# A change to a kernel

A Trainium2 kernel in raw Bass. Each change is traced through the code before it is run; then its result is given, and at the end why.

## The inputs

From the reference program:

~~~python
D_MODEL = 1024
BATCH = 1
SEQ = 256
DEPTH = 1
CHUNK = 64
N_META = 16
Q_BLOCK = 128
HEAD_DIM = 64
ROPE_DIM = HEAD_DIM // 4
ROPE_THETA = 500000.0
SB_HEADS = 8
DSA_HEADS = 8
KV_LATENT = 128
NOPE_DIM = HEAD_DIM - ROPE_DIM
IDX_HEADS = 8
IDX_DIM = 64
TOPK_MAX = 256
N_GROUPS = 4
EXP_PER_GROUP = 8
N_EXPERTS = N_GROUPS * EXP_PER_GROUP
TOP_E = 2
D_EXPERT = 512
EXPERT_BLOCK = 128
NORM_EPS = 1e-6
SB_W = SB_HEADS * HEAD_DIM
DSA_W = DSA_HEADS * HEAD_DIM
SPLITS = (SB_W, SB_W, SB_W, DSA_W, KV_LATENT, ROPE_DIM, IDX_HEADS * IDX_DIM, IDX_DIM, IDX_HEADS, D_MODEL, D_MODEL)
IN_WIDTH = 3 * SB_W + DSA_W + KV_LATENT + ROPE_DIM + IDX_HEADS * IDX_DIM + IDX_DIM + IDX_HEADS + 2 * D_MODEL
DEPTH_2 = 2
PAD = Q_BLOCK - N_META
N_A_LAYERS = DEPTH_2 // 2
N_B_LAYERS = DEPTH_2 - N_A_LAYERS
RMS_EPS = 1e-6
GN_EPS = 1e-5
ROPE_THETA_2 = 10000.0
MASK_VALUE = -1e30
RET_HEADS = 4
RET_QK_DIM = D_MODEL // RET_HEADS
RET_V_DIM = 2 * D_MODEL // RET_HEADS
MLA_HEADS = 8
def setup_inputs(seed=0):
    out = dict(first_inputs(seed))
    for name, value in second_inputs(seed + 1).items():
        if name != "x":
            out[name + "_2"] = value
    return out
def setup_inputs(seed=0):
    import zlib
    import numpy as np
    out = dict(_drawn_inputs(seed))
    spreads = {}
    factors = {'norm_ffn_g': 2.832,
     'b_group': 8.0,
     'b_router': 6.598,
     'norm_mix_g_2': 4.588,
     'norm_ffn_g_2': 4.977,
     'ret_gn_g_2': 8.0,
     'mla_norm_kv_g_2': 8.0,
     'mla_kv_a_norm_g_2': 8.0,
     'mla_q_a_norm_g_2': 8.0,
     'final_g_2': 2.786}
    for name, (base, spread) in spreads.items():
        noise = np.random.default_rng([zlib.crc32(name.encode()), seed]).standard_normal(out[name].shape)
        drawn = base * np.exp(spread * noise) if base else spread * noise
        out[name] = __import__('jax').numpy.asarray(drawn.astype(out[name].dtype))
    for name, factor in factors.items():
        out[name] = (out[name] * factor).astype(out[name].dtype)
    return out
~~~

## The kernel

This version passes the check below. Parts that the changes do not touch are left out, as marked.

~~~python
from contextlib import ExitStack
import numpy as np
import concourse.bass as bass
from concourse import mybir
F32 = mybir.dt.float32
F32R = mybir.dt.float32r
I32 = mybir.dt.int32
ALU = mybir.AluOpType
ACT = mybir.ActivationFunctionType
AX = mybir.AxisListType
P = 128
D = 1024
META = 16
SEQ = 256
T = META + SEQ
CHUNK = 64
KB = D // P
# ... lines 18 to 21 left out
NG, EPG = 4, 8
NE = NG * EPG
# ... lines 24 to 28 left out
ITEMS = NE + OVER
# ... lines 30 to 55 left out
FIRST_SLAB = {}
for _n, (_name, _b) in enumerate(SLABS):
    FIRST_SLAB.setdefault(_name, _n)
N_FIRST = FIRST_SLAB["ret_qk"]
# ... lines 60 to 102 left out
def program(nc, a, out):
# ... lines 104 to 108 left out
    WH = [place(f"wh{i}", [4096], base0 + 49152 + 16384 * i, F32R) for i in range(2)]
    WL = [place(f"wl{i}", [4096], base0 + 81920 + 16384 * i, F32R) for i in range(2)]
    RAWX = place("raw_x", [4096], base0 + 81920 + 16384)
# ... lines 112 to 117 left out
    H, ident, ones, rot, cosw, sinw, gains, rs = fixed.values()
# ... lines 119 to 123 left out
    def wl_of(n):
        return WL[n % 2] if n < N_FIRST else WL[(n + 1) % 2]
    def region(name, shape, off, dt=F32):
        assert R0 + off + 4 * int(np.prod(shape)) <= top, (name, R0 + off + 4 * int(np.prod(shape)) - top)
        return place(name, shape, R0 + off, dt)
    XPT += [region("expert_w6", [4096], 0), place("expert_w7", [4096], base0 + 98304),
            region("expert_w8", [4096], 55680)]
    B = 4 * T
    UH = region("UH", [KB, T], 0, F32R)
    UL = region("UL", [KB, T], 8 * B, F32R)
# ... lines 134 to 178 left out
    PERM = region("PERM", [NT, 2 * WIN], 17280)
# ... lines 180 to 187 left out
    DIAG = region("DIAG", [NT, 4, P], 29056)
# ... lines 189 to 201 left out
    TBL = region("TBL", [ITEMS + 1], ro, I32)
# ... lines 203 to 213 left out
    ST = [region(f"ST{i}", [3, T], 3264 * i) for i in range(2)]
    RO = [region("RO_even", [4, T], 6528), region("RO_odd", [4, T], 17408)]
    RSQ = [region("RSQ_even", [4, T], 10880), region("RSQ_odd", [4, T], 26112)]
    GRS = region("GRS", [T], 15232)
    RHI = region("RHI", [16, T], 59392, F32R)
    RLO = [region(f"RLO{h}", [4, T], 34816 + 6144 * h, F32R) for h in range(RH)]
# ... lines 220 to 230 stand in the diff
    NSQ = region("NSQ", [2, T], 77632)
    NACC = region("NACC", [T], 79808)
    ACC = region("ACC", [T], 80896)
    ACCQ = region("ACCQ", [T], 76544)
    RQS = region("RQS", [T], 82752)
    TH = region("TH", [FB, T], 17408, F32R)
# ... lines 237 to 263 left out
    with ExitStack() as ctx:
        def sem(name):
            return ctx.enter_context(nc.semaphore(name))
        PS = ctx.enter_context(nc.psum_tensor("PS", [P, 8, 512], F32))
        raw_full = [sem(f"raw_full{i}") for i in range(3)]
        raw_first = [sem(f"raw_first{i}") for i in range(4)]
        hi_first, lo_first, rs_first, in_scaled = sem("hi_first"), sem("lo_first"), sem("rs_first"), sem("in_scaled")
        hi_done = sem("hi_done")
        lo_done = sem("lo_done")
        unit_done = sem("unit_done")
        freed = {"act": sem("freed_act"), "dve": sem("freed_dve")}
        act_step, dve_step, pool_step = sem("act_step"), sem("dve_step"), sem("pool_step")
        const_in, norm_in, h_in, h_in2, sb_in, bnd_in, dsa_in, moe_in, tab2_in, meta2_in, mla_in = (
            sem(x) for x in ("const_in", "norm_in", "h_in", "h_in2", "sb_in", "bnd_in", "dsa_in", "moe_in", "tab2_in", "meta2_in", "mla_in"))
        dec_in = [sem(f"dec_in{i}") for i in range(3)]
        sq_done, ssq_done, var_done, std_done, nrm_done, nhi_done, nlo_done = (
            sem(x) for x in ("sq_done", "ssq_done", "var_done", "std_done", "nrm_done", "nhi_done", "nlo_done"))
        rot_mm, rot_free, rot_done = sem("rot_mm"), sem("rot_free"), sem("rot_done")
        tt_mm, tt_done = sem("tt_mm"), sem("tt_done")
        gb_sig, sb_neg, sb_z, sb_l, sb_sp, sb_x, sb_e, sb_y, sb_yh, sb_yd = (
            sem(x) for x in ("gb_sig", "sb_neg", "sb_z", "sb_l", "sb_sp", "sb_x", "sb_e", "sb_y", "sb_yh", "sb_yd"))
        ix_mm, ix_relu, ix_used, ix_neg = sem("ix_mm"), sem("ix_relu"), sem("ix_used"), sem("ix_neg")
        kv_mm, kv_done, yb_mm, yb_done = sem("kv_mm"), sem("kv_done"), sem("yb_mm"), sem("yb_done")
        at_l, at_m, at_b, at_e, at_p, at_t, at_ca = (
            sem(x) for x in ("at_l", "at_m", "at_b", "at_e", "at_p", "at_t", "at_ca"))
        z_done, z_hi, z_lo = sem("z_done"), sem("z_hi"), sem("z_lo")
        rt_exp, rt_gd, rt_m = sem("rt_exp"), sem("rt_gd"), sem("rt_m")
        perm_done, tbl_done, ka_zero, diag_done = (
            sem(x) for x in ("perm_done", "tbl_done", "ka_zero", "diag_done"))
        xp_full = [sem(f"xp_full{i}") for i in range(9)]
        xd_done, xw_done, xh_done, xs_done, xt_done, xhid_done, xtr_done, xht_done, xy_done, xye_done, gt_done, xc_done = (
            sem(x) for x in ("xd_done", "xw_done", "xh_done", "xs_done", "xt_done", "xhid_done", "xtr_done",
                             "xht_done", "xy_done", "xye_done", "gt_done", "xc_done"))
        moe_hidden, moe_out, perm_half, dst_done, gt_half, slot_done = (
            sem(x) for x in ("moe_hidden", "moe_out", "perm_half", "dst_done", "gt_half", "slot_done"))
        rank_done, rank_free, rows_done, rows_read, xd_half, xw_half = (
            sem(x) for x in ("rank_done", "rank_free", "rows_done", "rows_read", "xd_half", "xw_half"))
# ... lines 301 to 307 stand in the diff
        rlo_last = sem("rlo_last")
        hi_piece, lo_piece = sem("hi_piece"), sem("lo_piece")
        acc_done, rs_done, col_mm, col_done, msq_done, xm_done, g2_done, h_new, f_gate, gate_t, hg_done = (
            sem(x) for x in ("acc_done", "rs_done", "col_mm", "col_done", "msq_done", "xm_done", "g2_done",
                             "h_new", "f_gate", "gate_t", "hg_done"))
        out_done = [sem(f"out_done{i}") for i in range(2)]
        f_sig, f_hi, f_lo = (sem(x) for x in ("f_sig", "f_hi", "f_lo"))
        stored = sem("stored")
# ... lines 316 to 320 left out
        def sbank(s):
            return PS[:, 4 + s, :]
# ... lines 323 to 329 left out
        def _(sp):
            def load(dst, src, s):
                sp.dma_start(dst, src).then_inc(s, 16)
            def slab(n):
                if n >= 3:
                    sp.wait_ge(lo_done, n - 2)
                if FIRST_SLAB["ret_v"] <= n - 3 < FIRST_SLAB["ret_gate"]:
                    sp.wait_ge(unit_done, UNIT0["rv"] + 3 * (n - 3 - FIRST_SLAB["ret_v"]) + 1)
                name, blocks = SLABS[n]
                load(raw(n)[:, 0:blocks * P], a[name][n - FIRST_SLAB[name]], raw_full[n % 3])
# ... lines 340 to 345 left out
            load(ones[:], a["c_ones"], norm_in)
            slab(1)
# ... lines 348 to 351 left out
            slab(2)
# ... lines 353 to 355 left out
            for n in range(3, 11):
                slab(n)
            sp.wait_ge(rot_done, 10)
            load(BND[:], a["bound"], bnd_in)
            sp.wait_ge(unit_done, SLAB_UNITS[9])
# ... lines 361 to 363 left out
            slab(12)
            sp.wait_ge(sb_yd, PAIRS)
            slab(11)
            sp.wait_ge(yb_mm, 4)
            slab(13)
# ... lines 369 to 371 left out
            sp.wait_ge(unit_done, UNIT0["wo"])
            for name in ("RB", "DESC", "utri", "THR", "IOTA", "WRT", "EBASE", "SLOT"):
                load(small[name][:], a["m_" + name], moe_in)
            sp.wait_ge(lo_done, 12)
            load(XPT[2][:], a["w2"][1], xp_full[2])
            sp.wait_ge(lo_done, 13)
            load(XPT[0][:], a["w13"][1, 0], xp_full[0])
            sp.wait_ge(lo_done, 14)
            load(XPT[1][:], a["w13"][1, 1], xp_full[1])
            sp.wait_ge(unit_done, UNIT0["wo"] + 4)
            load(XPT[3][:], a["w13"][0, 0], xp_full[3])
            load(XPT[5][:], a["w2"][0], xp_full[5])
            sp.wait_ge(unit_done, UNIT0["wo"] + 8)
            load(XPT[4][:], a["w13"][0, 1], xp_full[4])
            sp.wait_ge(nrm_done, 8)
            load(H[:, :, 0:META], a["meta2"], meta2_in)
            load(XPT[6][:], a["w13"][2, 0], xp_full[6])
            load(XPT[7][:], a["w13"][2, 1], xp_full[7])
            sp.wait_ge(ssq_done, 2)
            load(XPT[8][:], a["w2"][2], xp_full[8])
            for e in (3, 4):
                s = e % 2
                sp.wait_ge(xh_done, e - 2)
# ... lines 395 to 400 stand in the diff
                for s in (1, 0):
                    e = sp.value_load(TBL[0:1, bass.ds(i + (2 - s), 1)], min_val=0, max_val=NE - 1)
                    sp.wait_ge(xh_done, i + (1 - s))
                    expert(e, s)
                    sp.wait_ge(xy_done, i + (1 - s))
                    load(XPT[3 * s + 2][:], a["w2"][e], xp_full[3 * s + 2])
            e = sp.value_load(TBL[0:1, bass.ds(items - 1, 1)], min_val=0, max_val=NE - 1)
            sp.wait_ge(xht_done, items)
# ... lines 409 to 422 stand in the diff
            decay(1)
            ahead = FIRST_SLAB["ret_o"] + 2
            for n in range(FIRST_SLAB["ret_gate"] + 1, ahead):
                slab(n)
            sp.wait_ge(gate_t, 16)
            decay(2)
            sp.wait_ge(st_done, 3)
            decay(3)
            for n in range(ahead, FIRST_SLAB["kv_c"]):
                slab(n)
# ... lines 433 to 435 left out
            for n in range(FIRST_SLAB["kv_c"], len(SLABS)):
                slab(n)
            for half in range(2):
                k = slice(4 * half, 4 * half + 4)
                sp.wait_ge(out_done[half], 4)
                load(out[:, k, :], OUT[:, k, META:], stored)
            sp.wait_ge(stored, 32)
        @block.tensor
        def _(pe):
# ... lines 445 to 448 left out
            def product(g, n, at_, nk, xh, xl, ready={}, c0=0):
                bank_free(g)
                wh, wl = WH[n % 2], wl_of(n)
                for k in range(nk):
# ... lines 453 to 455 left out
                    for j, (w, x) in enumerate(((wh, xh), (wh, xl), (wl, xh))):
# ... lines 457 to 459 left out
            def slab_ready(n):
                pe.wait_ge(lo_done, n + 1)
            def token_major(g, n, nk, width, col, xh, xl, t0):
                bank_free(g)
                for k in range(nk):
                    c = k * width + col
                    for j, (x, w) in enumerate(((xh, WH[n % 2]), (xl, WH[n % 2]), (xh, wl_of(n)))):
# ... lines 467 to 469 left out
            def token_tail(g, n):
                bank_free(g)
                for k in range(KB):
                    j = k % 4
                    mm = pe.matmul(PS[32 * j:32 * j + 32, g % 4, 0:512], XT[:, k, :], raw(n)[:, 512 * k:512 * k + 512],
# ... lines 475 to 482 left out
            def products_as_split(g, count, n, nk, xh, xl, parts, c0=0, before=lambda k: None):
                for u in range(count):
                    bank_free(g + u)
                wh, wl = WH[n % 2], wl_of(n)
# ... lines 487 to 498 left out
            def total(count, acc, bank, c0=0):
                pe.wait_ge(acc_done, count)
                pe.matmul(bank[:, c0:T], ones[:], acc[:, c0:], start=True, stop=True).then_inc(ssq_done, 1)
# ... lines 502 to 516 left out
            for u in range(4):
# ... lines 518 to 523 left out
                if u == 2:
                    pe.wait_ge(norm_in, 16)
                    pe.wait_ge(sq_first, KB - 1)
                    pe.matmul(sbank(0)[:, 0:T], ones[:], UMA[:], start=True, stop=True).then_inc(ssq_done, 1)
# ... lines 528 to 727 left out
            def routed(k):
# ... lines 729 to 742 left out
                pe.wait_ge(sq_done, summed[0])
# ... lines 744 to 750 left out
            for n in (12, 13):
                if n == 12:
                    slab_ready(n)
                for u in range(4):
                    m = 4 * (n - 12) + u
                    if 4 <= m < 7:
                        pe.wait_ge(lo_piece, 9 + u + 1)
# ... lines 758 to 833 left out
            def hidden(i, s, first=False):
                x, loads = buffers(i, s)
                pe.wait_ge(xht_done, i + (s + 1))
                for half in range(2):
                    if first and half == 1:
                        pe.wait_ge(xw_done, 2)
                    pe.wait_ge(xp_full[3 * x + half], loads)
# ... lines 841 to 847 left out
                mm.then_inc(xh_done, 1)
# ... lines 849 to 852 left out
            def outputs(i, s):
                pe.wait_ge(xht_done, i + (s + 3))
                pe.wait_ge(xye_done, i + (s + 2))
                x, loads = buffers(i, s)
                pe.wait_ge(xp_full[3 * x + 2], loads)
# ... lines 858 to 863 left out
            def combine(i, s):
                pe.wait_ge(xye_done, i + (s + 3))
# ... lines 866 to 872 left out
            items = pe.value_load(TBL[0:1, ITEMS:ITEMS + 1], min_val=NE // 2, max_val=ITEMS // 2) * 2
# ... lines 874 to 883 left out
            pe.nop().then_inc(unit_done, 1)
# ... lines 885 to 898 left out
                outputs(i, 0)
                turned(i, 1)
                combine(i, 0)
                outputs(i, 1)
                combine(i, 1)
            expert_pair(2)
# ... lines 905 to 925 stand in the diff
                                           start=(k == 0 and j == 0), stop=(k == KB - 1 and j == 2))
                        if k == KB - 1:
                            mm.then_inc(unit_done, 1)
            def both_norms(k):
                pe.wait_ge(sq_done, 16 + k + 1)
                mm = pe.matmul(sbank(0)[:, META:T], G2[:, k, :], SQ3[:, k, META:], start=(k == 0), stop=(k == KB - 1))
                if k == KB - 1:
                    mm.then_inc(ssq_done, 1)
            pe.wait_ge(g2_done, 2)
# ... lines 935 to 958 stand in the diff
            for h in range(RH):
                slab_ready(n + h)
                if h == 0:
                    pe.wait_ge(xt_done, 1)
                token_tail(UNIT0["rv"] + 3 * h, n + h)
                for j, t0 in enumerate(TOK3[:2]):
                    token_major(UNIT0["rv"] + 3 * h + 1 + j, n + h, KB, 512, 0, *UT, t0)
            n = FIRST_SLAB["ret_gate"]
            def ret_scores(h):
                for j, (c, mk) in enumerate(KEY_COLS):
# ... lines 969 to 972 left out
                    if j == 2:
                        pe.wait_ge(rke_done, h + 1)
# ... lines 975 to 979 left out
            for h in range(4):
                slab_ready(n + h)
                if h == 3:
                    pe.wait_ge(rqk_done, 8)
# ... lines 984 to 987 left out
            def ret_out(k0, k1):
                g, n = UNIT0["rwo"], FIRST_SLAB["ret_o"]
                if k0 == 0:
                    slab_ready(n)
                    for u in range(2):
                        bank_free(g + u)
                for k in range(k0, k1):
# ... lines 995 to 999 left out
                    for u in range(2):
                        c = (16 * u + k) * P
                        for j, (w, x) in enumerate(((WH[n % 2], RHI[:, k, :]), (WH[n % 2], RLO[k // 4][:, k % 4, :]),
                                                    (wl_of(n), RHI[:, k, :]))):
# ... lines 1004 to 1205 left out
            pe.wait_ge(acc_done, 49)
            pe.matmul(sbank(0)[:, META:T], ones[:], NACC[:, META:], start=True, stop=False)
            pe.wait_ge(sq_done, 16 + 50)
            pe.matmul(sbank(0)[:, META:T], ones[:], NSQ[:, 1, META:], start=False, stop=True).then_inc(ssq_done, 1)
        @block.scalar
        def _(act):
            steps = [0]
            def link(ins):
                steps[0] += 1
                ins.then_inc(act_step, 1)
                act.wait_ge(act_step, steps[0])
            def loads(n):
                return 16 * (n // 3 + (1 if n % 3 else 0))
            def hi(n):
                act.wait_ge(raw_full[n % 3], loads(n))
                if n >= 2:
                    act.wait_ge(unit_done, SLAB_UNITS[n - 2])
                w = SLABS[n][1] * P
                act.activation(WH[n % 2][:, 0:w], raw(n)[:, 0:w], ACT.Copy).then_inc(hi_done, 1)
# ... lines 1225 to 1228 left out
            def hi_part(n, q):
                if q == 0:
                    act.wait_ge(raw_full[n % 3], loads(n))
                    act.wait_ge(unit_done, SLAB_UNITS[n - 2])
                w = SLABS[n][1] * P // 4
                c = slice(w * q, w * q + w)
                act.activation(WH[n % 2][:, c], raw(n)[:, c], ACT.Copy)\
                    .then_inc(hi_piece if q < 3 else hi_done, 1)
            def squares(dst, src, nb=1):
                act.activation(dst, src, ACT.Square).then_inc(sq_done, nb)
# ... lines 1239 to 1248 left out
            def scaled(dst, src, gain, k, c0=0):
                c = GAINS[gain] + k
                act.activation(dst, src, ACT.Copy, scale=gains[:, c:c + 1]).then_inc(nhi_done, 1)
            ring = [0]
            def ring_square(src, c0=0):
                j = ring[0]
                ring[0] += 1
                if j >= 2:
                    act.wait_ge(acc_done, 8 + j - 1)
                act.activation(NSQ[:, j % 2, c0:], src, ACT.Square).then_inc(sq_done, 1)
            def hi_of_first(n, q):
                c = slice(1024 * q, 1024 * q + 1024)
                act.activation(WH[n][:, c], RAW[n][:, c], ACT.Copy).then_inc(hi_first if q < 3 else hi_done, 1)
# ... lines 1262 to 1271 left out
            act.wait_ge(raw_full[1], loads(1))
# ... lines 1273 to 1282 left out
            act.activation(RCOL[:], sbank(3)[:, 0:4], ACT.Copy).then_inc(col_done, 1)
# ... lines 1284 to 1307 left out
            act.activation(SBNEG[:], SBM[:], ACT.Copy).then_inc(sb_neg, 1)
            act.activation(IDR[:], ident[:], ACT.Copy).then_inc(sb_neg, 1)
# ... lines 1310 to 1316 left out
            act.activation(WI[:], sbank(2)[:, 0:16].rearrange("p (t h) -> p t h", h=8), ACT.Copy).then_inc(tt_done, 1)
# ... lines 1318 to 1336 left out
            def sb_high(p):
                act.wait_ge(sb_y, p + 1)
                act.activation(YAH[:, p, META:], PS[:, p % 2, META:T], ACT.Copy).then_inc(sb_yh, 1)
            def expanded_keys(p, count):
                act.wait_ge(kv_mm, count)
                act.activation(KH[:, p, :], sbank(p)[:, 0:T], ACT.Copy).then_inc(kv_done, 1)
            def expanded_values(j, count):
                m = DSA_KEYS[j][1]
                act.wait_ge(kv_mm, count)
                act.activation(VH[0:m, j, :], value_bank(j)[0:m, :], ACT.Copy).then_inc(kv_done, 1)
            act.wait_ge(lo_done, 9)
# ... lines 1348 to 1368 left out
            act.wait_ge(lo_done, 11)
# ... lines 1370 to 1388 left out
            for i, (h, t) in enumerate(DSA_STEPS):
# ... lines 1390 to 1399 left out
                act.activation(pt[0:16, (3 + t) * P:(4 + t) * P], b[0:16, 2 * P:3 * P], ACT.Copy).then_inc(at_ca, 1)
# ... lines 1401 to 1405 left out
            for q in range(4):
                hi_part(12, q)
            for m in range(8):
                act.wait_ge(z_done, m + 1)
                act.activation(ZH[:, m, META:], ZT[:, m % 4, META:], ACT.Copy).then_inc(z_hi, 1)
            for q in range(4):
                hi_part(13, q)
            act.activation(small["ROOT"][:], ones[:, 0:1], ACT.Sqrt)
# ... lines 1414 to 1427 left out
            def window():
                act.activation(XW[:], sbank(0)[:, 0:2 * WIN * KB].rearrange("p (k w) -> p k w", k=KB), ACT.Copy)\
                    .then_inc(xw_done, 2)
            act.wait_ge(xd_half, 1)
            act.activation(XW[:, 0:4, :], sbank(0)[:, 0:8 * WIN].rearrange("p (k w) -> p k w", k=4), ACT.Copy)\
                .then_inc(xw_half, 1)
            act.wait_ge(xd_done, 2)
            act.activation(XW[:, 4:8, :], sbank(3)[:, 8 * WIN:16 * WIN].rearrange("p (k w) -> p k w", k=4), ACT.Copy)\
                .then_inc(xw_done, 2)
            act.wait_ge(tbl_done, 1)
            act.nop().then_inc(xye_done, 2)
            act.nop().then_inc(xht_done, 2)
            act.wait_ge(meta2_in, 16)
            act.activation(MSQ[:], H[:, :, 0:META], ACT.Square).then_inc(msq_done, 1)
            def gate(i, s):
                act.wait_ge(xh_done, i + (s + 1))
                act.activation(SG[s][:], PS[:, 5 + s, 0:P], ACT.Sigmoid).then_inc(xs_done, 1)
            def turned(i, s):
                act.wait_ge(xtr_done, i + (s + 1))
                act.activation(HT[s][:], PS[:, 5 + s, 2 * P:3 * P], ACT.Copy).then_inc(xht_done, 1)
            def outputs(i, s):
                act.wait_ge(xy_done, i + (s + 1))
                act.wait_ge(xc_done, i + (s + 1))
                act.activation(YS[s][:], PS[:, 7, 0:2 * P], ACT.Copy).then_inc(xye_done, 1)
            items = act.value_load(TBL[0:1, ITEMS:ITEMS + 1], min_val=NE // 2, max_val=ITEMS // 2) * 2
# ... lines 1453 to 1460 left out
            def expert_pair(i):
                gate(i, 0)
                gate(i, 1)
                act.wait_ge(xd_done, i + 4)
                window()
                turned(i, 0)
                outputs(i, 0)
# ... lines 1468 to 1485 stand in the diff
            root_mean(rs[:, META:], sbank(0)[:, META:T], D, "eps_squared").then_inc(std_done, 1)
            n = FIRST_SLAB["ret_qk"]
            for h in range(RH):
                hi(n + h + 2)
            act.wait_ge(col_mm, 2)
            act.activation(RCOL[:], sbank(3)[:, 0:4], ACT.Copy).then_inc(col_done, 1)
            act.wait_ge(col_done, 2)
            std(D, RS1, 2, c0=META)
            for h in range(RH):
# ... lines 1495 to 1497 left out
                hi(n + RH + h + 2)
            for s in range(4):
                for u in range(4):
                    j = 4 * s + u
                    act.wait_ge(freed["dve"], FREED[UNIT0["gate"] + j][1])
                    if j == 0:
                        act.wait_ge(rqk_done, 8)
# ... lines 1505 to 1507 left out
                hi(n + 2 * RH + s + 2)
# ... lines 1509 to 1518 left out
            for h in range(RH):
# ... lines 1520 to 1523 left out
                for v in range(4):
                    act.wait_ge(rn_done, 4 * h + v + 1)
                    act.activation(RHI[:, 4 * h + v, :], RSQ[h % 2][:, v, :], ACT.Copy).then_inc(rhi_done, 1)
            n = FIRST_SLAB["ret_o"]
            for s in range(4):
                for u in range(2):
# ... lines 1530 to 1532 left out
                    scaled(UH[:, m, :], H[:, m, :], "ffn0", m)
                    if s < 3 and u == 0:
                        hi(n + s + 2)
            def ffn(layer, c0=0):
                n = FIRST_SLAB[f"up{layer}"]
                hi(n + 1)
                std(D, c0=c0)
                f0 = FB * layer
                def high_hidden(p):
                    act.wait_ge(freed["dve"], FREED[UNIT0[f"up{layer}"] + 2 * p + 1][1])
                    act.activation(hidden_tiles(layer, p)[0][:, c0:], FU[p % 2][:, c0:], ACT.Copy).then_inc(f_hi, 1)
# ... lines 1544 to 1582 left out
            act.activation(RCOL[:], sbank(3)[:, 0:4], ACT.Copy).then_inc(col_done, 1)
# ... lines 1584 to 1602 left out
            for i, (h, t) in enumerate(MLA_STEPS):
# ... lines 1604 to 1609 left out
                if t == 0:
                    act.activation(pt[:, 0:P], b[:, 0:P], ACT.Copy)
                    act.activation(pt[0:16, 2 * P:3 * P], b[0:16, P:2 * P], ACT.Copy).then_inc(at_ca, 1)
                else:
                    act.activation(pt[:, 0:4 * P].rearrange("p (j q) -> p j q", j=2)[:, :, P:2 * P],
                                   b[:, 0:2 * P].rearrange("p (j q) -> p j q", j=2), ACT.Copy)
                    act.activation(pt[0:32, 4 * P:5 * P], b[0:32, 2 * P:3 * P], ACT.Copy).then_inc(at_ca, 1)
# ... lines 1617 to 1631 left out
            for s in range(8):
# ... lines 1633 to 1637 left out
                act.activation(HG[:, s, late], H[:, s, late], ACT.Copy, scale=gains[:, c:c + 1]).then_inc(hg_done, 1)
# ... lines 1639 to 1642 left out
        def _(dve):
            steps = [0]
            def link(ins):
                steps[0] += 1
                ins.then_inc(dve_step, 1)
                dve.wait_ge(dve_step, steps[0])
            def lo(n):
                dve.wait_ge(hi_done, n + 1)
                w = SLABS[n][1] * P
                dve.tensor_tensor(wl_of(n)[:, 0:w], raw(n)[:, 0:w], WH[n % 2][:, 0:w].bitcast(F32),
                                  ALU.subtract).then_inc(lo_done, 1)
            pieces = [0]
            def lo_part(n, q):
                if q < 3:
                    pieces[0] += 1
                    dve.wait_ge(hi_piece, pieces[0])
                else:
                    dve.wait_ge(hi_done, n + 1)
                w = SLABS[n][1] * P // 4
                c = slice(w * q, w * q + w)
                ins = dve.tensor_tensor(wl_of(n)[:, c], raw(n)[:, c], WH[n % 2][:, c].bitcast(F32), ALU.subtract)
                ins.then_inc(lo_done if q == 3 else lo_piece, 1)
            def freeing(ins, n=1):
                ins.then_inc(freed["dve"], n)
# ... lines 1667 to 1685 left out
            def lo_of_first(n, q):
# ... lines 1687 to 1689 left out
                else:
                    dve.wait_ge(hi_done, n + 1)
                dve.tensor_tensor(WL[n][:, c], RAW[n][:, c], WH[n][:, c].bitcast(F32),
                                  ALU.subtract).then_inc(lo_first if q < 3 else lo_done, 1)
            for k in range(KB):
                dve.wait_ge(nhi_done, k + 1)
                remainder(UL[:, k, :], H[:, k, :], UH[:, k, :], "mix", k).then_inc(nlo_done, 1)
# ... lines 1697 to 1706 left out
            def rotated(j, t, scratch, c0=0):
# ... lines 1708 to 1713 left out
                dve.tensor_tensor(t, t, scratch[j % 2][:, c0:], ALU.add).then_inc(rot_done, 1)
# ... lines 1715 to 1720 left out
            def sb_softplus(p):
                dve.wait_ge(sb_l, p + 1)
                dve.scalar_tensor_tensor(out=SB_L[p % 2][:], in0=PS[:, 4 + 2 * (p % 2):6 + 2 * (p % 2), 0:SBW], scalar=0.0,
                                         in1=SB_L[p % 2][:], op0=ALU.max, op1=ALU.add).then_inc(sb_sp, 1)
            def index_scores(j0, n):
                for j in range(j0, j0 + n):
# ... lines 1727 to 1730 left out
                    if h:
                        dve.wait_ge(ix_used, j)
                        dve.scalar_tensor_tensor(out=sc, in0=RL[j % 4][:, 0:nk], scalar=WI[:, t, h:h + 1], in1=sc,
                                                 op0=ALU.mult, op1=ALU.add).then_inc(ix_used, 1)
# ... lines 1735 to 1745 left out
            def key_mask(t):
# ... lines 1747 to 1750 left out
                dve.tensor_scalar(NEG[:, t, 0:nk], sc, -1.0, BIG, ALU.add, ALU.mult).then_inc(ix_neg, 1)
            def sb_out(p):
                dve.wait_ge(sb_yh, p + 1)
                dve.tensor_tensor(YAL[:, p, META:], PS[:, p % 2, META:T], YAH[:, p, META:].bitcast(F32),
                                  ALU.subtract).then_inc(sb_yd, 1)
# ... lines 1756 to 1798 left out
            def dsa_maxima(i):
# ... lines 1800 to 1805 left out
                dve.tensor_tensor_reduce(PR[i % 4][:, 0:nk], sbank(i % 4)[:, 0:nk], NEG[:, t, 0:nk], 1.0,
                                         -3.4e38, ALU.add, ALU.max, mx).then_inc(at_m, 1)
# ... lines 1808 to 1831 left out
            for m in range(8):
# ... lines 1833 to 1840 left out
                dve.tensor_tensor(ZT[:, m % 4, META:], ZT[:, m % 4, META:], GA[:, m, META:], ALU.add).then_inc(z_done, 1)
# ... lines 1842 to 1854 left out
            LG, RSC = q["LG"], q["RSC"]
# ... lines 1856 to 1860 left out
            for t in range(NT):
                ins = dve.scalar_tensor_tensor(out=LG[:, t, :], in0=sbank(1)[:, 36 * t:36 * t + 36], scalar=RSC[:, t:t + 1],
# ... lines 1863 to 1877 left out
            for t in range(NT):
                ins = dve.tensor_tensor(q["EM"][:, t, :].rearrange("p (g e) -> p g e", g=NG),
# ... lines 1880 to 1886 left out
            dve.tensor_tensor(q["MM"][:], q["O1"][:], q["O2"][:], ALU.add).then_inc(rt_m, 1)
            dve.tensor_tensor(q["M2"][:], q["M2"][:], q["M1"][:], ALU.subtract).then_inc(rt_exp, 1)
            CC, TA, TF, IO = q["CC"], q["TA"], q["TF"], q["IOTA"]
            DST, GATES, EBASE, CODE = q["DST"], q["GATES"], q["EBASE"], q["CODE"]
# ... lines 1891 to 1906 left out
            dve.tensor_tensor(CODE[:], CODE[:], rank, ALU.add).then_inc(rank_free, 1)
# ... lines 1908 to 1911 left out
            def window(pair):
# ... lines 1913 to 1915 left out
                for t in range(NT):
                    dve.wait_ge(perm_half, pair + (t + 1))
                    ins = dve.scalar_tensor_tensor(out=PERM[:, t, :], in0=IO[:], scalar=DST[:, 1, t:t + 1],
                                                   in1=PERM[:, t, :], op0=ALU.is_equal, op1=ALU.add)
                ins.then_inc(perm_done, 2)
            window(0)
            dve.wait_ge(rt_gd, 3)
            link(dve.tensor_reduce(q["PG"][:], q["GE"][:], AX.X, ALU.add))
            link(dve.scalar_tensor_tensor(out=GATES[:, 0, :], in0=q["M2"][:], scalar=1.0, in1=q["PG"][:],
                                          op0=ALU.add, op1=ALU.mult))
            link(dve.reciprocal(GATES[:, 0, :], GATES[:, 0, :]))
            link(dve.tensor_tensor(GATES[:, 1, :], GATES[:, 0, :], q["M2"][:], ALU.mult))
            for t in range(NT):
                for c, tile in enumerate((DST, GATES)):
                    for o in range(2):
                        ins = dve.tensor_scalar(DIAG[:, t, 2 * c + o, :], ident[:], tile[:, o, t:t + 1], None, ALU.mult)
                ins.then_inc(diag_done, 1)
            dve.wait_ge(diag_done, NT)
            dve.wait_ge(perm_done, 2)
            dve.tensor_scalar(DST[:], DST[:], -2.0 * WIN, None, ALU.add).then_inc(dst_done, 2)
# ... lines 1936 to 1940 left out
            link(dve.tensor_reduce(TF[0:1, ITEMS:ITEMS + 1], TA[0:1, 0:OVER // 2], AX.X, ALU.add))
            link(dve.tensor_scalar(TF[0:1, ITEMS:ITEMS + 1], TF[0:1, ITEMS:ITEMS + 1], float(NE // 2), None, ALU.add))
            dve.tensor_copy(TBL[0:1, :], TF[0:1, :]).then_inc(tbl_done, 1)
            dve.wait_ge(tbl_done, 1)
            dve.nop().then_inc(xc_done, 2)
            dve.nop().then_inc(slot_done, 1)
            def weights(i, s):
# ... lines 1948 to 1954 left out
                dve.tensor_scalar(q["SLOT"][:], q["SLOT"][:], float(WIN), None, ALU.add).then_inc(slot_done, 1)
                dve.tensor_tensor(GT[s][:], GT[s][:], GT2[s][:], ALU.add).then_inc(gt_done, 1)
# ... lines 1957 to 1961 left out
            items = dve.value_load(TBL[0:1, ITEMS:ITEMS + 1], min_val=NE // 2, max_val=ITEMS // 2) * 2
            def next_window(i):
# ... lines 1964 to 1967 left out
                dve.tensor_scalar(DST[:], DST[:], -2.0 * WIN, None, ALU.add).then_inc(dst_done, 2)
# ... lines 1969 to 1976 left out
            weights(0, 0)
            weights(0, 1)
            def expert_pair(i):
                next_window(i)
                weights(i, 0)
                weights(i, 1)
# ... lines 1983 to 2017 stand in the diff
                    g = UNIT0["rqk"] + 4 * h + 2 * p
                    b = g % 4
                    dve.wait_ge(unit_done, g + 2)
                    pair = PS[:, b:b + 2, 0:T]
                    dst_ = (RQ, RK)[p]
                    link(dve.tensor_tensor(R1[:], pair, bc(cosw[:].unsqueeze(1), [P, 2, T]), ALU.mult))
                    freeing(dve.tensor_tensor(R2[:], pair, bc(sinw[:].unsqueeze(1), [P, 2, T]), ALU.mult), 2)
                    dve.wait_ge(freed["dve"], FREED[g + 1][1])
                    dve.tensor_tensor(dst_[:, 2 * h, :], R1[:, 0, :], R2[:, 1, :], ALU.subtract)
# ... lines 2027 to 2032 stand in the diff
                c = GAINS["final"] + k
                dve.scalar_tensor_tensor(out=H[:, k, META:], in0=H[:, k, META:], scalar=gains[:, c:c + 1],
                                         in1=RS1[:, META:], op0=ALU.mult, op1=ALU.mult).then_inc(nrm_done, 1)
            for h in range(RH):
                lo(n + RH + h + 2)
                for u, j in enumerate((2, 0, 1)):
                    dve.wait_ge(freed["act"], FREED[UNIT0["rv"] + 3 * h + u][1])
                    dve.tensor_scalar(RVV[h][:, j, :], RVV[h][:, j, :], float(RV), VSUM[:, 3 * h + j:3 * h + j + 1],
                                      ALU.mult, ALU.subtract).then_inc(vc_done, 1)
# ... lines 2042 to 2046 left out
            for s in range(4):
                for u in range(4):
# ... lines 2049 to 2051 left out
                    freeing(dve.tensor_tensor(GATE[:, j, :], gbank(g)[:, 0:T], rs[:], ALU.mult))
                    if j:
                        silu(j - 1)
                if s < 3:
                    lo(n + 2 * RH + s + 2)
# ... lines 2057 to 2072 left out
            lo(n + 2 * RH + 5)
# ... lines 2074 to 2085 left out
            for v in range(4):
                k = 4 * (RH - 1) + v
                dve.wait_ge(rhi_done, k + 1)
                dve.tensor_tensor(RLO[RH - 1][:, v, :], RSQ[(RH - 1) % 2][:, v, :], RHI[:, k, :].bitcast(F32), ALU.subtract)\
                    .then_inc(rlo_last, 1)
            n = FIRST_SLAB["ret_o"]
            for s in range(4):
                for u in range(2):
                    m = 2 * s + u
                    add_to_h(UNIT0["rwo"] + m, m)
                    if m:
                        dve.wait_ge(nhi_done, 16 + m)
                        remainder(UL[:, m - 1, :], H[:, m - 1, :], UH[:, m - 1, :], "ffn0", m - 1).then_inc(nlo_done, 1)
# ... lines 2099 to 2101 left out
            remainder(UL[:, 7, :], H[:, 7, :], UH[:, 7, :], "ffn0", 7).then_inc(nlo_done, 1)
# ... lines 2103 to 2120 left out
            def scaled_sum(layer, s, c0=0):
# ... lines 2122 to 2125 left out
                dve.tensor_tensor(H[:, s, c0:], FT[s % 2][:, c0:], H[:, s, c0:], ALU.add).then_inc(h_new, 1)
            ffn(0)
            n = FIRST_SLAB["down0"]
            for s in range(8):
                scaled_sum(0, s)
                if s:
                    dve.wait_ge(nhi_done, 24 + s)
                    remainder(UL[:, s - 1, :], H[:, s - 1, :], UH[:, s - 1, :], "kv", s - 1).then_inc(nlo_done, 1)
# ... lines 2134 to 2136 left out
            remainder(UL[:, 7, :], H[:, 7, :], UH[:, 7, :], "kv", 7).then_inc(nlo_done, 1)
# ... lines 2138 to 2184 left out
            def mla_maxima(i):
# ... lines 2186 to 2191 left out
                dve.tensor_tensor_reduce(PR2[i % 2][:, 0:nk], sbank(i % 2)[:, 0:nk], NEG2[:, 144 * t:144 * t + nk], 1.0,
                                         -3.4e38, ALU.add, ALU.max, mx).then_inc(at_m, 1)
# ... lines 2194 to 2216 left out
            for s in range(2):
# ... lines 2218 to 2224 left out
                if s == 0:
                    lo(n + 2)
# ... lines 2227 to 2230 left out
            for s in range(8):
                scaled_sum(1, s, META)
                if n + s + 2 < len(SLABS):
                    lo(n + s + 2)
# ... lines 2235 to 2240 left out
        def _(pool):
# ... lines 2242 to 2245 left out
            for k in range(1, KB):
                pool.wait_ge(sq_done, k + 1)
                if k > 1:
                    pool.wait_ge(sq_first, k - 1)
                pool.tensor_tensor(UMA[:], UMA[:] if k > 1 else SQ[:, 0, :], SQ[:, k, :], ALU.add).then_inc(sq_first, 1)
# ... lines 2251 to 2264 left out
            for m in range(8):
                pool.wait_ge(z_hi, m + 1)
                pool.tensor_tensor(ZL[:, m, META:], ZT[:, m % 4, META:], ZH[:, m, META:].bitcast(F32), ALU.subtract)\
                    .then_inc(z_lo, 1)
            for k in range(1, KB - 1):
                pool.wait_ge(sq_done, 8 + k + 1)
                if k > 1:
                    pool.wait_ge(sq_first, KB - 1 + k - 1)
                pool.tensor_tensor(UMA[:, META:], (UMA[:] if k > 1 else UMT[:, 0, :])[:, META:], UMT[:, k, META:],
                                   ALU.add).then_inc(sq_first, 1)
            pool.wait_ge(tbl_done, 1)
            for k in range(KB):
                c = GAINS["final"] + k
                ins = pool.tensor_scalar(G2[:, k, :], ones[:], gains[:, c:c + 1], gains[:, c:c + 1], ALU.mult, ALU.mult)
            ins.then_inc(g2_done, 1)
            pool.wait_ge(g2_done, 1)
            pool.tensor_scalar(G2[:], G2[:], EPS, None, ALU.add).then_inc(g2_done, 1)
            pool.wait_ge(meta2_in, 16)
            c, c2 = GAINS["final"], GAINS["mix0"]
# ... lines 2284 to 2289 stand in the diff
                    taken[0] += 1
                    pool.wait_ge(sq_done, 16 + taken[0])
                    if m == 0 and first is None:
                        continue
                    if m > 1 or (m == 1 and first is not None):
                        pool.wait_ge(acc_done, taken[0] - 1)
                    left = (src(0) if m == 1 else dst[:]) if first is None else (first if m == 0 else dst[:])
                    pool.tensor_tensor(dst[:, c0:], left[:, c0:], src(m)[:, c0:], ALU.add)\
# ... lines 2298 to 2304 stand in the diff
            accumulate(NACC1, lambda m: SQ3[:, m, :], 8, None, META)
            for h in range(RH):
                if h < 2:
                    pool.wait_ge(rqk_done, 8)
                else:
                    pool.wait_ge(st_mm, 3 * (h - 1))
                pool.tensor_copy(RKE[h % 2][:].rearrange("p b (j c) -> p b j c", j=4),
                                 RK[:, 2 * h:2 * h + 2, 240:272].unsqueeze(2).broadcast_to([P, 2, 4, 32]))\
                    .then_inc(rke_done, 1)
            for k in range(4 * (RH - 1)):
                h, v = k // 4, k % 4
                pool.wait_ge(rhi_done, k + 1)
                pool.tensor_tensor(RLO[h][:, v, :], RSQ[h % 2][:, v, :], RHI[:, k, :].bitcast(F32), ALU.subtract)\
                    .then_inc(rlo_done, 1)
            def ffn(layer, c0=0):
                for p in range(FB):
                    pool.wait_ge(f_hi, FB * layer + p + 1)
                    th, tl = hidden_tiles(layer, p)
                    pool.tensor_tensor(tl[:, c0:], FU[p % 2][:, c0:], th[:, c0:].bitcast(F32), ALU.subtract)\
# ... lines 2324 to 2328 left out
            pool.wait_ge(acc_done, 24)
            pool.tensor_scalar(ACC[:], NACC[:], EPS * 4 * P / D, None, ALU.mult).then_inc(msq_done, 1)
            pool.tensor_scalar(ACCQ[:], NACC[:], EPS * 6 * P / D, None, ALU.mult).then_inc(msq_done, 1)
            pool.wait_ge(msq_done, 3)
# ... lines 2333 to 2344 left out
def constants():
# ... lines 2346 to 2350 left out
    c["c_ones"] = np.ones((P, P), f4)
    i, j = np.indices((P, P))
    c["c_negu"] = np.where(i >= j, -1.0, 0.0).astype(f4)
    c["c_negones"] = -np.ones((P, P), f4)
    c["m_utri"] = (i < j).astype(f4)
    def swap(period, half):
        r = np.zeros((P, P), f4)
        for m in range(P):
# ... lines 2359 to 2361 left out
            elif w < 2 * half:
# ... lines 2363 to 2483 left out
~~~

## The check

Each version is built for the chip and then run in the instruction-level simulator with its race detector on. The run must end, and the outputs must be finite and agree with the reference within bounds. A version can fail by a data race, a semaphore race, a deadlock, NaN or inf, wrong values, a read of memory that it has not written, or a refusal by the build. The simulator fills memory that was never written with NaN and refuses most reads of bytes that still belong to an earlier tile. The race detector takes semaphore waits and drains, with what follows from them, as order. Queue order serves between TensorE's matmuls and transposes, except in the row-tile case below; on another engine it does not order a compute instruction's write after an earlier compute instruction's read, whatever the distance. It also counts as data races, when nothing orders them, two engines on one PSUM bank and 32-partition quadrant, reads included; two matmuls from different row tiles of one tiling mode into one bank and quadrant; and two Pool instructions in which different Q7 cores both read or both write the same 16 partitions, the cores being counted from each operand's start partition. A wait on an engine's compute instruction covers its earlier compute instructions. Most reads of SBUF or PSUM bytes last written under another tensor's name are refused, padding included.

## Change 1, to the kernel above

~~~diff
--- before.py
+++ after.py
@@ -220,11 +220,12 @@
     G2 = region("G2", [KB, P], 43392)
     RS1 = region("RS1", [T], 47488)
     NACC1 = region("NACC1", [T], 48576)
-    SQ3 = region("SQ3", [KB, T], 64384)
+    SQ3 = region("SQ3", [KB, T], 17408)
+    WHX = region("WHX", [4096], 55680, F32R)
     MSQ = region("MSQ", [KB, META], 74144)
     XM = region("XM", [KB, META], 74656)
     GFG = region("GFG", [KB], 74112)
-    XT = region("XT", [KB, 32], 59392)
+    XT = region("XT", [KB, 32], 72064)
     RCOL = region("RCOL", [4], 83872)
     VSUM = region("VSUM", [12], 83904)
     RKE = [place(f"RKE{i}", [2, P], base0 + 114688 + 4 * (KB * T + 3 * P + T * i)) for i in range(2)]
@@ -301,7 +302,8 @@
         sq_first = sem("sq_first")
         xt_done = sem("tail_done")
         gsig_done = sem("gsig_done")
-        rqk_done, rke_done = sem("rqk_done"), sem("rke_done")
+        rqk_done, rke_done, meta_hi, ms_step = (
+            sem(x) for x in ("rqk_done", "rke_done", "meta_hi", "ms_step"))
         st_mm, st_done, vc_done, gr_done, rsum_done, rsq_done, gv_mm, gvar, gstd, rn_done, rhi_done, rlo_done = (
             sem(x) for x in ("st_mm", "st_done", "vc_done", "gr_done", "rsum_done", "rsq_done", "gv_mm",
                              "gvar", "gstd", "rn_done", "rhi_done", "rlo_done"))
@@ -395,6 +397,8 @@
                 expert(e, s)
                 sp.wait_ge(xy_done, e - 2)
                 load(XPT[3 * s + 2][:], a["w2"][e], xp_full[3 * s + 2])
+            sp.wait_ge(xh_done, 3)
+            slab(N_FIRST)
             sp.wait_ge(tbl_done, 1)
             items = sp.value_load(TBL[0:1, ITEMS:ITEMS + 1], min_val=NE // 2, max_val=ITEMS // 2) * 2
             with sp.Fori(4, items - 2, 2) as i:
@@ -409,14 +413,15 @@
             expert(e, 1)
             sp.wait_ge(xye_done, items)
             load(XPT[5][:], a["w2"][e], xp_full[5])
-            slab(N_FIRST)
             load(rot[:], a["rot_mla"], tab2_in)
             load(cosw[:], a["cos_ret"], tab2_in)
             load(sinw[:], a["sin_ret"], tab2_in)
+            sp.wait_ge(xht_done, items + 1)
+            slab(N_FIRST + 1)
             sp.wait_ge(moe_hidden, 1)
             def decay(h):
                 load(DEC[h % 3][:], a["decay"][h], dec_in[h % 3])
-            for n in range(N_FIRST + 1, FIRST_SLAB["ret_gate"] + 1):
+            for n in range(N_FIRST + 2, FIRST_SLAB["ret_gate"] + 1):
                 slab(n)
             sp.wait_ge(rqk_done, 8)
             decay(0)
@@ -905,21 +910,16 @@
             with pe.Fori(4, items, 2) as i:
                 expert_pair(i)
             pe.nop().then_inc(moe_hidden, 1)
-            pe.wait_ge(msq_done, 1)
-            pe.wait_ge(sq_done, 17)
-            for k in range(KB):
-                pe.matmul(sbank(1)[:, 0:META], ones[:], MSQ[:, k, :], start=(k == 0), stop=(k == KB - 1))
+            pe.wait_ge(xm_done, 3)
+            pe.wait_ge(xye_done, items + 2)
+            pe.matmul(sbank(1)[:, 0:META], ones[:], MSQ[:, 0, :], start=True, stop=True)
+            slab_ready(N_FIRST)
             def first_units(us, ks):
-                wh, wl = WH[N_FIRST % 2], wl_of(N_FIRST)
+                wh, wl = WHX, wl_of(N_FIRST)
                 for k in ks:
                     pe.wait_ge(nhi_done, 8 + k + 1)
                     pe.wait_ge(nlo_done, 8 + k + 1)
                     for u in us:
-                        if k == 0:
-                            if u < 3:
-                                pe.wait_ge(lo_piece, 12 + u + 1)
-                            else:
-                                slab_ready(N_FIRST)
                         c = (u * KB + k) * P
                         for j, (w, x) in enumerate(((wh, UH), (wh, UL), (wl, UH))):
                             mm = pe.matmul(gbank(UNIT0["rqk"] + u)[:, 0:T], w[:, c:c + P], x[:, k, :],
@@ -935,24 +935,21 @@
             n = N_FIRST
             for u in range(4):
                 bank_free(UNIT0["rqk"] + u)
-            both_norms(0)
-            first_units((0, 1), range(0, 1))
-            both_norms(1)
-            first_units((0, 1), range(1, 2))
-            both_norms(2)
-            first_units((0, 1), range(2, 3))
-            both_norms(3)
-            first_units((0, 1), range(3, 4))
-            both_norms(4)
-            first_units((2, 3), range(0, 4))
-            for k in range(5, KB):
+            for k in range(KB):
+                first_units((0, 1), range(k, k + 1))
                 both_norms(k)
-            first_units(range(4), range(4, KB))
-            total(8, NACC1, sbank(2), META)
+            first_units((2, 3), range(KB))
             for h in range(1, RH):
-                slab_ready(n + h)
+                if h > 1:
+                    slab_ready(n + h)
                 for u in range(4):
+                    if h == 1 and u < 3:
+                        pe.wait_ge(lo_piece, 12 + u + 1)
+                    elif h == 1:
+                        slab_ready(n + h)
                     product(UNIT0["rqk"] + 4 * h + u, n + h, 8 * u, KB, *U)
+                    if h == 1 and u == 0:
+                        total(8, NACC1, sbank(2), META)
                 if h == 1:
                     scale_columns(rs_done, 1)
             n = FIRST_SLAB["ret_v"]
@@ -1468,18 +1465,18 @@
                 turned(i, 1)
                 outputs(i, 1)
             expert_pair(2)
+            act.wait_ge(xm_done, 2)
+            act.activation(UH[:, :, 0:META], XM[:], ACT.Copy).then_inc(meta_hi, 1)
+            act.wait_ge(raw_full[N_FIRST % 3], loads(N_FIRST))
+            act.activation(WHX[:], RAWX[:], ACT.Copy).then_inc(hi_done, 1)
             with act.Fori(4, items, 2) as i:
                 expert_pair(i)
-            hi_part(N_FIRST, 0)
-            act.wait_ge(xm_done, 2)
-            act.activation(UH[:, :, 0:META], XM[:], ACT.Copy)
             for m in range(KB):
                 act.wait_ge(moe_out, m + 1)
                 act.activation(UH[:, m, META:], H[:, m, META:], ACT.Copy, scale=GFG[:, m:m + 1]).then_inc(nhi_done, 1)
                 act.activation(SQ3[:, m, META:], H[:, m, META:], ACT.Square).then_inc(sq_done, 1)
-                if m in (0, 2, 3):
-                    hi_part(N_FIRST, 1 + max(0, m - 1))
-            hi(N_FIRST + 1)
+            for q in range(4):
+                hi_part(N_FIRST + 1, q)
             norms[0] += 1
             act.wait_ge(ssq_done, norms[0])
             root_mean(rs[:, 0:META], sbank(1)[:, 0:META], D, "eps")
@@ -1983,35 +1980,39 @@
                 gated(i, 0)
                 gated(i, 1)
             expert_pair(2)
+            dve.wait_ge(meta_hi, 1)
+            dve.tensor_tensor(UL[:, :, 0:META], XM[:], UH[:, :, 0:META].bitcast(F32), ALU.subtract)
+            dve.wait_ge(hi_done, N_FIRST + 1)
+            dve.tensor_tensor(wl_of(N_FIRST)[:], RAWX[:], WHX[:].bitcast(F32), ALU.subtract).then_inc(lo_done, 1)
             with dve.Fori(4, items, 2) as i:
                 expert_pair(i)
             dve.wait_ge(xc_done, items + 2)
             def split_of_sum(m):
                 dve.wait_ge(nhi_done, 8 + m + 1)
-                if m == 0:
-                    dve.tensor_tensor(UL[:, :, 0:META], XM[:], UH[:, :, 0:META].bitcast(F32), ALU.subtract)
                 dve.scalar_tensor_tensor(out=UL[:, m, META:], in0=H[:, m, META:], scalar=GFG[:, m:m + 1],
                                          in1=UH[:, m, META:].bitcast(F32), op0=ALU.mult, op1=ALU.subtract)\
                     .then_inc(nlo_done, 1)
-            for m in range(8):
+            def add_experts(m):
                 dve.tensor_tensor(H[:, m, META:], gbank(m // 2)[:, SEQ * (m % 2):SEQ * (m % 2) + SEQ],
                                   H[:, m, META:], ALU.add).then_inc(moe_out, 1)
+            for m in range(4):
+                add_experts(m)
+            dve.wait_ge(moe_out, 4)
+            freeing(dve.nop(), 3)
+            split_of_sum(0)
+            for m in range(4, 8):
+                add_experts(m)
+                split_of_sum(m - 3)
             dve.wait_ge(moe_out, 8)
-            freeing(dve.nop(), 5)
-            lo_part(N_FIRST, 0)
-            split_of_sum(0)
-            lo_part(N_FIRST, 1)
-            for m in range(1, 4):
+            freeing(dve.nop(), 2)
+            for m in range(5, 8):
                 split_of_sum(m)
-            lo_part(N_FIRST, 2)
-            lo_part(N_FIRST, 3)
-            for m in range(4, 8):
-                split_of_sum(m)
+            lo_part(N_FIRST + 1, 0)
             inverse()
             dve.wait_ge(tab2_in, 48)
             dve.tensor_tensor(cosw[:], cosw[:], rs[:], ALU.mult)
             link(dve.tensor_tensor(sinw[:], sinw[:], rs[:], ALU.mult))
-            lo(N_FIRST + 1)
+            dve.wait_ge(acc_done, 8)
             n = FIRST_SLAB["ret_qk"]
             for h in range(RH):
                 for p in range(2):
@@ -2027,6 +2028,9 @@
                     dve.tensor_tensor(dst_[:, 2 * h + 1, :], R2[:, 0, :], R1[:, 1, :], ALU.add)\
                         .then_inc(rqk_done, 1)
                     dve.wait_ge(rqk_done, 2 * h + p + 1)
+                    if h == 0 and p == 0:
+                        for q in range(1, 4):
+                            lo_part(n + 1, q)
                 lo(n + h + 2)
             inverse(RS1, META)
             for k in range(KB):
@@ -2284,6 +2288,13 @@
             pool.tensor_tensor(GFG[:], gains[:, c:c + KB], gains[:, c2:c2 + KB], ALU.mult).then_inc(xm_done, 1)
             pool.tensor_tensor(XM[:], H[:, :, 0:META], gains[:, c2:c2 + KB].unsqueeze(2).broadcast_to([P, KB, META]),
                                ALU.mult).then_inc(xm_done, 1)
+            pool.wait_ge(msq_done, 1)
+            for k in range(1, KB):
+                ins = pool.tensor_tensor(MSQ[:, 0, :], MSQ[:, 0, :], MSQ[:, k, :], ALU.add)
+                if k < KB - 1:
+                    ins.then_inc(ms_step, 1)
+                    pool.wait_ge(ms_step, k)
+            ins.then_inc(xm_done, 1)
             taken = [0]
             def accumulate(dst, src, nb, first=None, c0=0):
                 for m in range(nb):
@@ -2298,7 +2309,7 @@
                         .then_inc(acc_done, 2 if m == 1 and first is None else 1)
             def ring(m):
                 return NSQ[:, m % 2, :]
-            pool.wait_ge(xm_done, 2)
+            pool.wait_ge(xm_done, 3)
             pool.wait_ge(moe_out, 8)
             pool.tensor_tensor(XT[:], H[:, :, 240:272], GFG[:].unsqueeze(2).broadcast_to([P, KB, 32]), ALU.mult)\
                 .then_inc(xt_done, 1)
~~~

### Trace

1. The hunks in order.
- Layout: SQ3 moves from 64384 to 17408, WHX [4096] F32R is new at 55680, and XT moves from 59392 to 72064.
- Semaphores meta_hi and ms_step are new.
- SP: slab(N_FIRST) issues after `xh_done, 3`, and slab(N_FIRST+1) after `xht_done, items + 1`. The rest start at N_FIRST+2.
- PE: one MSQ matmul into bank 5 behind xm_done 3 and xye_done items+2. first_units uses WHX, and its order with both_norms changes. The total moves after h=1, u=0, and h=1 waits by lo_piece.
- ACT: UH meta and WHX are written before the loop, and slab N_FIRST+1 is split in quarters.
- DVE: UL meta and the low part come before the loop. The expert adds interleave with the splits, freeing is 3+2, and acc_done 8 is waited.
- Pool: MSQ is summed in place, xm_done reaches 3, and XT waits for 3.

2. Slab numbers. wo is slabs 12 and 13, so N_FIRST is 14. wl_of(14) is WL[1] at base0+98304, the address of RAWX and expert_w7. `wl = RAWX - WHX` is an in-place subtract with equal indices. The loads follow lo_done 12, 13 and 14 for XPT[2], [0], [1], and wo+4 and wo+8 for XPT[3], [5], [4]. That fits slot 0 = RAW and slot 1 = WH0, WH1, WL0. Slot 2 is XPT[6..8], and it is loaded only for item 2.

3. Can the early slab(14) overwrite expert_w7 in use? Item 2 is the third hidden, and `mm.then_inc(xh_done, 1)` ends both halves. SP waits for 3, so RAWX is free. slab's own lo_done wait is 12, already met. ACT waits raw_full[2] at loads(14) = 16*5 = 80: slabs 2, 5, 8, 11, 14. The count agrees.

4. WHX covers 55680..72064, exactly expert_w8, which item 2's output product reads. ACT writes it after expert_pair(2), whose outputs(2,0) waited `xy_done, 3`. Read before write is ordered. WHX is fully written under its own name. DVE waits hi_done 15, writes WL[1] and raises lo_done to 15, and PE waits that in slab_ready(14). The largest column is (3*8+7)*128+128 = 4096. The writer is ScalarE into F32R, legal as for WH.

5. UH meta lies in 0..8704 and UL meta ends at 8704+7*1088+64 = 16384, all inside expert_w6. ACT has waited xh_done 4 in its gates, so item 2's hidden is over. XM comes from Pool, xm_done 2. DVE writes UL meta behind meta_hi 1. No loop buffer can share 0..16384, since w6 was live beside those buffers in pair 2. PE's later nhi_done and nlo_done waits cover these earlier writes on the same engines.

6. Pool chain: k=1 has no predecessor. k=1..6 raise ms_step 1..6, each waited, and k=7 raises xm_done to 3. msq_done 1 guards ACT's MSQ write. All operands start at partition 0, so the cores keep their own partitions. The single PE product with ones gives the same sum. Bank 5 was last read by ACT and DVE for the experts. xye_done items+2 means all ACT outputs are finished, and the transposes before them followed DVE's reads.

7. slab(15) goes to RAW[0] = XPT[0], last read by hidden(items-2). xht_done starts at 2, so items+1 means items-1 turned, which includes item items-2. That closes it.
Slab 16 waits for moe_hidden.
Slab 17 goes to RAW[2] = XPT[2], and its lo_done 15 is now met early. Is item items-2's output product still reading? moe_hidden's PE nop follows combine(items-2,1), which waited xye_done items+2, hence every xy_done. The Trainium skill warns that a nop's increment does not show completion of matmuls, but here the preceding wait already proves those reads complete.

8. SQ3 at 17408..26112 crosses PERM. ACT writes SQ3[m] only after moe_out m+1, DVE got there after xc_done items+2, and ACT itself waited the last xd_done. Readers after that: both_norms ends in ssq_done, then std_done, which inverse() follows, and Pool ends at acc_done 8 (2 for m=1, plus six). DVE waits for 8 before the rope. If RQ lies there (its line is left out), both readers are closed.

9. DVE adds. m=0..3 clear banks 0 and 1, then the nop frees 3. split 0 waits nhi_done 9, which ACT raises after moe_out 1. m=4 is followed by split 1, and m=7 by split 4. Splits 5..7 come last, so all eight occur. PE calls bank_free for all four units before the first product, so its last wait needs the second nop. There is no bank conflict between DVE's reads and PE's first products.

10. Pieces: slab 15 takes hi_piece and lo_piece 13, 14, 15, then hi_done and lo_done 16. PE h=1 u=0 waits lo_piece 13, made before the rope. u=1 waits 14, which DVE makes after h=0 p=0, needing only units 0 and 1. total waits acc_done 8, from Pool alone. ACT's hi(16) waits for slab 14's units, which depend on no h=1 product. lo(16) writes WL[1] after that hi. No cycle appears.
WH[1] and WL[0], old slot 1, are written after moe_out 8 and xc_done.

11. PE groups: banks 0 and 1 interleave with bank 4, then banks 2 and 3 run. Each bank starts once at k=0, so no start clears another open group. unit_done rises 0, 1, then 2, 3, and DVE's g+2 waits match.

12. XT at 72064..73088 stays under GFG at 74112 and above WHX. It is read by token_tail behind PE's wait for acc_done 8 in total, which covers Pool's earlier write of XT. RHI 59392..76800 covers it, but is written after the retention outputs. Does another buffer (R1, R2, DEC, GATE) enter 55680..73088 too early? Those lines are left out. XT's bytes were inside the old SQ3.

13. The riskiest new access is WHX over expert_w8, closed by ACT's `xy_done` wait; next is the rope over SQ3, closed by `dve.wait_ge(acc_done, 8)`. Every counted wait is reached by its own increments. What remains is the unseen placement of a few tiles. The forecast is a pass.

Verdict before the run: it passes the check (chance of passing: 77 in 100).

### Result

The version passed the check.

## Why change 1 passed

A near version failed with a data race:

~~~text
RaceCondition: Single-core race (core 0)
WRITE(RQ_186) without proper synchronization with prior op READ(SQ3_215) which is Pool instruction #74, but this WRITE is only synchronized with Pool instructions through #72.
Prior Instruction I-12791 :  PL TensorTensor out=[dt.float32@NACC1_214_set+16:[[272, 128], [1, 256]]] in=[dt.float32@SQ3_215_set+16:[[2176, 128], [1, 256]], dt.float32@SQ3_215_set+288:[[2176, 128], [1, 256]]] op=AluOpType.add  update:S[acc_done]+=2
[cut]
~~~

From that version to this one:

~~~diff
--- before.py
+++ after.py
@@ -2013,4 +2013,5 @@
             dve.tensor_tensor(cosw[:], cosw[:], rs[:], ALU.mult)
             link(dve.tensor_tensor(sinw[:], sinw[:], rs[:], ALU.mult))
+            dve.wait_ge(acc_done, 8)
             n = FIRST_SLAB["ret_qk"]
             for h in range(RH):
~~~

The riskiest edit moves `SQ3` to `region("SQ3", [KB, T], 17408)`, so it spans 17408 to 26112. Its readers are PE in `both_norms` and Pool in `accumulate(NACC1, lambda m: SQ3[:, m, :], 8, None, META)`. DVE's rope then writes `RQ`.

The PE reads reach DVE through `ssq_done`, ACT's `std_done` and `inverse()`. Nothing in that chain covers Pool's sum. The near version lacks `dve.wait_ge(acc_done, 8)`. Its message pairs WRITE(RQ_186) with READ(SQ3_215) by Pool #74, with DVE synchronized only through #72. The printed instruction is the first add, of k=0 and k=1 (`SQ3_215_set+16` and `+288`), with `acc_done` += 2. The message thus also shows that `RQ` shares bytes with `SQ3`, which the printed layout omits.

With the wait, the m=1 add gives 2 and m=2 to 7 give six more. The value 8 therefore means all seven adds have completed, and the rope starts afterwards. The wait cannot close a cycle: Pool's sum needs ACT's squares, its own earlier steps and `moe_out` 8, and DVE raises `moe_out` to 8 before it reaches this wait.

In the kernel before the change, `SQ3` lay at 64384 to 73088. That `RQ` did not reach there is likely, but its line is left out.

The rule comes from the check's text and the message: a write needs a semaphore path from another engine's earlier read.

On a chip. No chip run of this version is shown, and a pass in the simulator leaves that open.

The trace in hindsight. Step 8 decided it: it counts `acc_done` to 8, names Pool as a second reader beside the PE and ACT chain, and closes the rope with the added wait. It left open whether `RQ` lies over `SQ3`; the near version's message settles that it does. Step 2's slot map and step 12's doubt about other tiles in 55680 to 73088 rested on left-out lines. Step 5's claim about loop buffers was inferred from `expert_w6` being live. The pass settles these for the checker, with no failing access found.

To carry over. When a buffer is moved onto bytes that a later stage writes, list every engine that reads it and find a counted wait from each one to the first new writer; here the PE readers were covered by an existing chain and the Pool reader needed its own.
